# A change to a kernel

A Trainium2 kernel in raw Bass. Each change is traced through the code before it is run; then its result is given, and at the end why.

## The inputs

From the reference program:

~~~python
D_MODEL = 1024
BATCH = 1
SEQ = 1024
DEPTH = 1
GRID_W = 64
CTX_LEN = 256
HY_WIDTH = D_MODEL // 4
NA_HEAD_DIM = 64
NA_WIDTH = D_MODEL // 2
NA_HEADS = NA_WIDTH // NA_HEAD_DIM
LRU_WIDTH = D_MODEL // 4
LRU_BLOCKS = 4
MIX_WIDTH = HY_WIDTH + NA_WIDTH + LRU_WIDTH
IN_WIDTH = 3 * HY_WIDTH + 3 * NA_WIDTH + 2 * LRU_WIDTH
HY_ORDER = 2
HY_SHORT_CONV = 3
HY_BANDS = 16
HY_EMB = 2 * HY_BANDS + 1
HY_FILTER_HIDDEN = 64
HY_FAST_DECAY = 0.3
HY_SLOW_DECAY = 1.5
HY_DECAY_TARGET = 1e-2
NA_WIN_ROWS = 8
NA_WIN_COLS = 16
NA_COL_BLOCK = 16
NA_KEY_COLS = 32
LRU_CONV = 4
LRU_C = 8.0
D_FF = -(-8 * D_MODEL // (3 * 256)) * 256
RMS_EPS = 1e-6
NEG_INF = -1e30
kernel_name = 'hybrid_hyena_natten_rglru_diffusion_block'
~~~

The reference program's inputs, by name, type and shape:

~~~text
x: float32 [1, 1024, 1024]
c: float32 [1, 1024]
ctx: float32 [1, 256, 1024]
c_ctx: float32 [1024]
ada_w: float32 [1, 1024, 6144]
ada_b: float32 [1, 6144]
g_mix_pre: float32 [1, 1024]
g_mix_post: float32 [1, 1024]
g_ffn_pre: float32 [1, 1024]
g_ffn_post: float32 [1, 1024]
w_in: float32 [1, 1024, 2816]
w_out: float32 [1, 1024, 1024]
hy_conv_w: float32 [1, 3, 768]
hy_conv_b: float32 [1, 768]
hy_f_w1: float32 [1, 33, 64]
hy_f_b1: float32 [1, 64]
hy_f_w2: float32 [1, 64, 64]
hy_f_b2: float32 [1, 64]
hy_f_w3: float32 [1, 64, 1024]
hy_f_freq: float32 [1, 2, 64]
hy_bias: float32 [1, 2, 256]
na_rpb: float32 [1, 8, 15, 31]
lru_conv_w: float32 [1, 4, 256]
lru_conv_b: float32 [1, 256]
lru_wa: float32 [1, 2, 4, 64, 64]
lru_ba: float32 [1, 2, 256]
lru_wi: float32 [1, 2, 4, 64, 64]
lru_bi: float32 [1, 2, 256]
lru_lam: float32 [1, 2, 256]
ffn_w_gu: float32 [1, 1024, 5632]
ffn_w_down: float32 [1, 2816, 1024]
~~~

## The kernel

This version passes the check below. Parts that the changes do not touch are left out, as marked.

~~~python
import math
from contextlib import ExitStack
import numpy as np
import concourse.bass as bass
from concourse import mybir
F32 = mybir.dt.float32
F32R = mybir.dt.float32r
ALU = mybir.AluOpType
ACT = mybir.ActivationFunctionType
AX = mybir.AxisListType.X
ds = bass.ds
P = 128
D = 1024
SEQ = 1024
CTX = 256
KT = D // P
# ... lines 17 to 19 left out
HY = D // 4
# ... lines 21 to 31 left out
J_CTX, J_LAT, J_OUT, J_FFN = 0, 10, 54, 70
E_OUT, E_GU = 54, 70
RAD = 8
GRP = P // RAD
GU_JOBS, DOWN_JOBS = 2 * FT, 24
LRU_AFTER = (1, 3, 5, 7)
JOBS = J_FFN + 2 * (GU_JOBS + DOWN_JOBS)
def host_tables():
    t = np.arange(SEQ)
    i = np.arange(P)
    ang = np.pi * ((i[:, None] * (2 * i[None, :] + 1)) % 512) / 256
    c1 = np.stack([np.cos(ang), -np.sin(ang)], 1)
    mf = np.zeros((GRP, P, P))
    for g in range(P):
        q, G = g // GRP, g % GRP
        for j in range(RAD):
            f, sign = (g + 256 * j, 1.0) if j < 4 else (255 - g + 256 * (j - 4), -1.0)
            for b in range(RAD):
                psi = np.pi * ((b * (2 * f + 1)) % 4096) / 2048
                zre, zim, row = q * 16 + b, q * 16 + 8 + b, q * RAD + j
# ... lines 52 to 57 stand in the diff
    ang = np.float32(2 * math.pi) * tt[:, None] * bands[None, :]
    z = np.concatenate([tt[:, None], np.cos(ang), np.sin(ang)], 1).astype(np.float32).T
    deltas = np.abs(np.linspace(math.log(1e-2) / 0.3, math.log(1e-2) / 1.5, HY, dtype=np.float32))
    decay = np.exp(-tt[:, None] * deltas[None, :]).astype(np.float32)
    sel = np.zeros((32, GRID_W, GRID_W), np.float32)
    q = np.arange(GRID_W)
    start = np.clip(q - WIN_C // 2, 0, GRID_W - WIN_C)
    for kc in range(GRID_W):
        for qc in range(GRID_W):
            if start[qc] <= kc < start[qc] + WIN_C:
                sel[kc - qc + WIN_C - 1, kc, qc] = 1.0
            else:
                sel[31, kc, qc] = 1.0
    sel = np.concatenate([sel, sel], 2).reshape(32, GRID_W * P)
# ... lines 72 to 77 stand in the diff
        "ones": np.ones((P, P), np.float32),
    }
def units():
    out = []
    for r in range(0, ROWS, 2):
        k0 = min(max(r - WIN_R // 2, 0), ROWS - WIN_R)
        k1 = min(max(r + 1 - WIN_R // 2, 0), ROWS - WIN_R) + WIN_R
        if k1 - k0 > WIN_R:
            out.append((r, k0, k1 - k0, 14))
        else:
            out.append((r, k0, k1 - k0, k0 - r + 7 - 1))
    return out
UNITS = units()
def program(nc, A, out):
    ctx = ExitStack()
    with ctx:
        base = 16512
        def at(name, off, shape, dt=F32):
            return nc.alloc_sbuf_tensor_at(name, [P] + list(shape), dt, offset=base + off)
        def sem(name):
            return ctx.enter_context(nc.semaphore(name))
        P_HY, P_Q, P_KV, P_XG, H_, S_, SM = 24576, 49152, 65536, 116736, 124928, 157696, 206848
        arena = nc.alloc_sbuf_tensor("arena", [P, 212832 // 4], F32)
        raw = at("raw", 0, [2, D])
        w_hi = at("w_hi", 8192, [2, D], F32R)
        w_lo = at("w_lo", 16384, [2, D], F32R)
# ... lines 104 to 112 left out
        kacc = at("kacc", 106496, [D])
# ... lines 114 to 116 left out
        kabs = at("kabs", 16384, [2, D])
# ... lines 118 to 124 left out
        w3s = at("w3s", H_ + 20480, [D])
# ... lines 126 to 130 left out
        mprod = at("mprod", S_ + 4096, [D])
        macc = at("macc", S_ + 8192, [2, 2, P])
        ada0 = at("ada0", S_ + 12288, [4, D])
        dec = at("dec", S_ + 40960, [KT, HY])
        xin = at("xin", S_ + 32768, [2, D])
        xmod = at("xmod", S_ + 40960, [2, D])
        hb2_hi = at("hb2_hi", S_, [KT, HALF], F32R)
        hb2_lo = at("hb2_lo", S_ + 16384, [KT, HALF], F32R)
        xstat = at("xstat", S_ + 28672, [2, D])
        xsqr = at("xsqr", S_ + 36864, [D])
# ... lines 141 to 144 left out
        conv = at("conv", H_ + 24576, [2, SEQ])
        mf_t, ms_t, mi_t = at("mf_t", 0, [GRP, P]), at("ms_t", 8192, [GRP, P]), at("mi_t", 16384, [GRP, P])
        kspec = at("kspec", S_, [GRP, 2, HY])
        zt = at("zt", S_ + 32768, [GRP, HY])
        wt = at("wt", P_HY, [2 * RAD, HY])
        yb = at("yb", P_HY + 16384, [2, HY])
        wst = at("wst", P_HY + 18432, [3, HY])
        hyb = at("hyb", P_HY + 21504, [2, HY])
        hy0 = P_KV + 8 * 5120
        zs = at("zs", hy0, [4, 2, HY])
        prod = at("prod", hy0, [2, 2, HY])
        c1_t, c1i_t = at("c1_t", hy0 + 8192, [2, P]), at("c1i_t", hy0 + 9216, [2, P])
        zh = at("zh", H_ + 24576, [4, 2, HY])
        mix_hy = at("mix_hy", P_HY, [2, SEQ])
        bias = at("bias", H_, [HEADS, 23, GRID_W])
        A0 = H_ + 47104
        selt = at("selt", A0, [GRID_W, P])
        pr = at("pr", A0, [2, 832])
        pT = at("pT", A0 + 6656, [2, 7, P])
        qh, ql = at("qh", A0 + 13824, [SEQ], F32R), at("ql", A0 + 17920, [SEQ], F32R)
# ... lines 165 to 172 stand in the diff
        ada1 = at("ada1", P_HY + 14336, [2, D])
        x1 = at("x1", S_, [KT, SEQ])
        yo = [at("yo0", P_KV, [KT, HALF]), at("yo1", P_KV + 16384, [KT, HALF])]
        xr2 = at("xr2", P_HY + 8192, [4, D])
        yd = at("yd", S_ + 32768, [KT, HALF])
        hb3_hi = at("hb3_hi", S_ + 32768, [KT, HALF], F32R)
        hb3_lo = at("hb3_lo", P_KV + 32768, [KT, HALF], F32R)
        ysq = at("ysq", S_ + 2048, [HALF])
        yacc = at("yacc", S_ + 6144, [HALF])
        x1sq = at("x1sq", H_ + 16384, [KT, HALF])
        ost = at("ost", S_ + 32768, [4, D])
        a_hi = at("a_hi", P_HY, [FT, HALF], F32R)
        a_lo = at("a_lo", P_HY + 45056, [FT, HALF], F32R)
        F0 = P_HY + 90112
        g_t = at("g_t", F0, [HALF])
        sq = at("sq", F0, [2, HALF])
        a_f = at("a_f", F0 + 4096, [HALF])
        rstd = at("rstd", F0 + 6144, [HALF])
        nrm = at("nrm", F0 + 8192, [HALF])
        so = [SM]
        def small(name, shape):
            n = 4 * int(np.prod(shape))
            n = -(-n // 32) * 32
            t = at(name, so[0], shape)
            so[0] += n
            assert so[0] <= 212832 - 0, so[0]
            return t
        ident = small("ident", [P])
        ones = small("ones", [P])
        colA = small("colA", [96])
        colB = small("colB", [48])
# ... lines 204 to 209 stand in the diff
        gmix = small("gmix", [KT])
        gffn = small("gffn", [KT])
        ssq = small("ssq", [10])
        rx = small("rx", [10])
        lam = small("lam", [8, 4])
        hbias = small("hbias", [8])
        amax = small("amax", [2, 4])
        asum = small("asum", [2, 4])
        ps = ctx.enter_context(nc.psum_tensor("ps", [P, 8, 512], F32))
        raw_ld = [sem("raw_ld0"), sem("raw_ld1")]
        hi_done, lo_done, job_done, acc_free = sem("hi_done"), sem("lo_done"), sem("job_done"), sem("acc_free")
        ada_ld = [sem("ada_ld0"), sem("ada_ld1")]
        mix_ld = [sem(f"mix_ld{q}") for q in range(4)]
        mod_done, mod_rd = sem("mod_done"), sem("mod_rd")
        macc_ok, kspec_ld, nrm_ok, kh_ok = [sem(n) for n in ("macc_ok", "kspec_ld", "nrm_ok", "kh_ok")]
        ks_out = [sem("ks_out0"), sem("ks_out1")]
        spec = nc.dram_tensor("spec", (2, P, GRP, HY), F32, kind="Internal").ap()
        k_tab, k_s1, k_zs, kv_ps, kv_ok, k_acc = [sem(n) for n in ("k_tab", "k_s1", "k_zs", "kv_ps", "kv_ok", "k_acc")]
        k_out = [sem(f"k_out{r}") for r in range(4)]
        h_tab, f1_ps, f1_ev, f2_ps, p_ok, yb_ok, i1_ps, i1_ev, i2_ps, zh_ok, t2_ok = [
# ... lines 230 to 232 left out
        par_ld, flt_ld, dec_ld = sem("par_ld"), sem("flt_ld"), sem("dec_ld")
# ... lines 234 to 238 left out
        silt_ok, sil_ok, silp_ok = sem("silt_ok"), sem("sil_ok"), sem("silp_ok")
        f_ps, f_arg, f_sin = sem("f_ps"), sem("f_arg"), sem("f_sin")
        k_ps, k_dec, k_abs, k_eo, k_sum = [sem("k_" + n) for n in ("ps", "dec", "abs", "eo", "sum")]
# ... lines 242 to 249 left out
        st_free, st_ok, v_tp, v_ev, qk_done, mx_ok, exp_ok, t_done, pt_d, pt_a, pv_done, rec_ok, o_ok, ot_done, ot_free, modp, att_x = [
            sem(n) for n in ("st_free", "st_ok", "v_tp", "v_ev", "qk_done", "mx_ok", "exp_ok", "t_done", "pt_d",
                             "pt_a", "pv_done", "rec_ok", "o_ok", "ot_done", "ot_free", "modp", "att_x")]
# ... lines 253 to 261 left out
        w_in = A["w_in"][0].rearrange("(k p) n -> p k n", p=P)
        w_out = A["w_out"][0].rearrange("(k p) n -> p k n", p=P)
        w_gu = A["ffn_w_gu"][0].rearrange("(k p) n -> p k n", p=P)
        w_dn = A["ffn_w_down"][0].rearrange("(k p) n -> p k n", p=P)
        ada = A["ada_w"][0].rearrange("(k p) n -> p k n", p=P)
        x_tok = A["x"][0]
        c_tok = A["ctx"][0]
        BLOCKS = [(c_tok, 0, 2, 1, J_CTX, 10), (x_tok, 0, 4, 0, J_LAT, 22), (x_tok, 4, 4, 0, J_LAT + 22, 22)]
        TILES = [(src, t0 + t) for src, t0, cnt, _, _, _ in BLOCKS for t in range(cnt)]
        HB = [(hb_hi, hb_lo), (hb2_hi, hb2_lo), (hb_hi, hb_lo)]
        HS = [slice(0, HALF), slice(HALF, SEQ)]
        def mix_src(k, h):
            src = (mix_hy[:, k] if k < 2 else p_q[:, k - 2] if k < 6 else p_xg[:, k - 6])
            return src[:, HS[h]]
        def bias_ps(g, half):
            v = ps[64 * half:64 * half + 64, g % 4, 0:480].rearrange("p (j h r) -> p h r j", j=4, h=HEADS)
            return v[:, :, 1:15, :] if half == 0 else v[:, :, 0:14, :]
        def s_all(s):
            return ps[:, 2 * (s % 2):2 * (s % 2) + 2, :].rearrange("p a b -> p (a b)")
        @block.sync
# ... lines 282 to 287 stand in the diff
                src = r8(src)
                sp.dma_start(rowsA[off:off + src.shape[0], :], src).then_inc(par_ld, 16)
                off += src.shape[0]
            off = 0
            for name in ("hy_conv_w", "hy_conv_b", "lru_conv_w", "lru_conv_b", "lru_ba", "lru_bi", "lru_lam"):
                src = A[name][0] if len(A[name].shape) == 3 else A[name]
                for r in range(src.shape[0]):
                    v = r8(src[r])
                    sp.dma_start(rowsB[off:off + v.shape[0], :], v).then_inc(par_ld, 16)
                    off += v.shape[0]
            sp.dma_start(rowsC[0:1, 0:64], A["hy_f_b1"]).then_inc(par_ld, 16)
            sp.dma_start(rowsC[1:2, 0:64], A["hy_f_b2"]).then_inc(par_ld, 16)
            sp.dma_start(rowsC[2:4, 0:64], A["hy_f_freq"][0]).then_inc(par_ld, 16)
            sp.dma_start(zf[0:33, :], A["zfeat"]).then_inc(flt_ld, 16)
            sp.dma_start(w12[0:33, 0, :], A["hy_f_w1"][0]).then_inc(flt_ld, 16)
            sp.dma_start(w12[0:64, 1, :], A["hy_f_w2"][0]).then_inc(flt_ld, 16)
            sp.dma_start(w3s[0:64, :], A["hy_f_w3"][0]).then_inc(flt_ld, 16)
            sp.dma_start(dec[:], A["decay"]).then_inc(dec_ld, 16)
            sp.dma_start(c1_k[:].rearrange("p a n -> p (a n)"), A["c1"]).then_inc(k_tab, 16)
            sp.dma_start(mf_k[:].rearrange("p a n -> p (a n)"), A["mf"]).then_inc(k_tab, 16)
# ... lines 308 to 322 left out
            def ada_dma(dst, q, n, src, landed):
                if n is not None:
                    sp.wait_ge(mod_rd, n)
                sp.dma_start(dst[:, q, :].rearrange("p (k n) -> p k n", n=P), src).then_inc(landed[q], 16)
            def lru_w_dma():
                sp.wait_ge(l_zero, 1)
                for g, name in enumerate(("lru_wa", "lru_wi")):
                    for d in range(2):
                        for c in range(2):
                            for e in range(2):
                                sp.dma_start(l_w[64 * e:64 * e + 64, g * 4 + d * 2 + c, 64 * e:64 * e + 64],
                                             A[name][0, d, 2 * c + e]).then_inc(lw_ld, 16)
# ... lines 335 to 351 left out
            sp.dma_start(mf_t[:].rearrange("p a n -> p (a n)"), A["mf"]).then_inc(h_tab, 16)
            sp.dma_start(ms_t[:].rearrange("p a n -> p (a n)"), A["ms"]).then_inc(h_tab, 16)
            sp.dma_start(mi_t[:].rearrange("p a n -> p (a n)"), A["mi"]).then_inc(h_tab, 16)
            sp.wait_ge(l_done, 4)
            sp.dma_start(c1_t[:].rearrange("p a n -> p (a n)"), A["c1"]).then_inc(h_tab, 16)
            sp.dma_start(c1i_t[:].rearrange("p a n -> p (a n)"), A["c1i"]).then_inc(h_tab, 16)
# ... lines 358 to 364 left out
            for o in range(2):
# ... lines 366 to 371 left out
                if o == 0:
                    sp.wait_ge(c_ok, 6)
                    sp.dma_start(hyb[:].rearrange("p a b -> p (a b)"),
                                 A["hy_bias"].rearrange("a o c -> a (o c)").broadcast_to([P, 2 * HY])).then_inc(hyb_ld, 16)
# ... lines 376 to 385 left out
            sp.dma_start(rpbr[0:120, 0:31], A["na_rpb"][0].rearrange("h r c -> (h r) c")).then_inc(rp_ld, 16)
            sp.wait_ge(i1_ps, 32)
            sp.dma_start(selt[0:32, :, :], A["sel"].rearrange("j (k q) -> j k q", q=P)).then_inc(sel_ld, 16)
            sp.wait_ge(z_tp, 2)
            for b in range(2):
                ada_dma(ada1, b, 15 + b, ada[:, :, (16 + b) * P:(17 + b) * P], ada_ld)
            with sp.Fori(1, 16) as i:
                for b in range(2):
                    ada_dma(ada1, b, i * 2 + (15 + b), ada[:, :, ds((i * 2 + (16 + b)) * P, P)], ada_ld)
            sp.wait_ge(pv_done, 64)
            sp.wait_ge(mod_done, 50)
# ... lines 397 to 436 left out
        def _(act):
            def split(J, half, b):
# ... lines 439 to 441 left out
                act.activation(w_hi[:, b, :], raw[:, b, :], ACT.Copy).then_inc(hi_done, 1)
# ... lines 443 to 465 left out
            act.activation(sil_t[:], colA[:, 80:96], ACT.Tanh, scale=0.5).then_inc(silt_ok, 1)
# ... lines 467 to 471 left out
            def column_pass(n):
# ... lines 473 to 475 left out
                act.activation(zs_k[:, n % 4].rearrange("p a c -> p (a c)"), ps[:, n % 4, :], ACT.Copy).then_inc(k_zs, 1)
# ... lines 477 to 500 left out
            def tile_head(n, blk, t):
# ... lines 502 to 504 left out
                act.activation(HB[blk][0][:, :, t * P:(t + 1) * P],
                               xmod[:, n % 2, :].rearrange("p (k n) -> p k n", n=P), ACT.Copy).then_inc(x_hi, 1)
# ... lines 507 to 562 left out
            def channels_in(c):
                act.wait_ge(c_tp, c + 1)
                act.activation(tm[:, :, c // 2, (c % 2) * P:(c % 2) * P + P],
                               ps[:, 4 + 2 * (c % 2):6 + 2 * (c % 2), :].rearrange("p a (t n) -> p (a t) n", n=P),
                               ACT.Copy).then_inc(c_ev, 1)
            channels_in(0)
            channels_in(1)
            for o in range(2):
                for n in range(8):
# ... lines 572 to 575 left out
                    act.activation(zs[:, n % 4].rearrange("p a c -> p (a c)"), ps[:, n % 4, :], ACT.Copy).then_inc(f1_ev, 1)
# ... lines 577 to 579 left out
                for G in range(GRP):
# ... lines 581 to 584 left out
                    act.activation(wst[:, N % 3, :], ps[:, 2 + G % 2, 0:HY], ACT.Copy).then_inc(i1_ev, 1)
            for g in range(1, 16, 2):
                act.wait_ge(b_ps, g + 1)
                act.activation(bias[0:64, :, 0:14, 4 * g:4 * g + 4], bias_ps(g, 0), ACT.Copy)
                act.activation(bias[64:128, :, 0:14, 4 * g:4 * g + 4], bias_ps(g, 1), ACT.Copy).then_inc(b_eva, 1)
            act.wait_ge(b_evd, 8)
            act.wait_ge(b_eva, 8)
            act.activation(bias[64:128, :, 15:23, :], bias[64:128, :, 3:11, :], ACT.Copy).then_inc(b_eva, 1)
            with act.Fori(0, 4) as hp:
                act.wait_ge(st_free, hp + 1)
                act.wait_ge(cols_ok, 1)
                act.activation(vst[:], p_kv[:, ds(hp + 4, 1), :].rearrange("p a n -> p (a n)"), ACT.Copy).then_inc(vst_ok, 1)
                act.activation(kh[:], p_kv[:, ds(hp, 1), :].rearrange("p a n -> p (a n)"), ACT.Copy)
                act.activation(qh[:], p_q[:, ds(hp, 1), :].rearrange("p a n -> p (a n)"), ACT.Copy).then_inc(kh_ok, 1)
                act.wait_ge(v_tp, hp + 1)
                act.activation(vtm[:, 4:8, :], ps[:, 5, :].rearrange("p (a b) -> p a b", b=P), ACT.Copy)
                act.activation(vtm[:, 8:10, :], ps[:, 6, 0:256].rearrange("p (a b) -> p a b", b=P), ACT.Copy).then_inc(v_ev, 1)
                for s in range(17):
                    if s < 16:
                        L = UNITS[s // 2][2] * GRID_W
                        act.wait_ge(mx_ok, hp * 16 + (s + 1))
                        act.activation(pr[:, s % 2, 0:L], pr[:, s % 2, 0:L], ACT.Exp,
                                       bias=amax[:, s % 2, 2:3], accum_out=asum[:, s % 2, 0:1])
                        act.activation(pr[:, s % 2, L:L + CTX], s_all(s)[:, L:L + CTX], ACT.Exp,
                                       bias=amax[:, s % 2, 2:3], accum_out=asum[:, s % 2, 1:2]).then_inc(exp_ok, 1)
                    if s >= 1:
                        u = s - 1
# ... lines 612 to 617 stand in the diff
                            ins = act.activation(pT[0:64, u % 2, 6, :], ps[0:64, 6, 256:384], ACT.Copy)
                        ins.then_inc(pt_a, 1)
            act.wait_ge(ot_free, 34)
            def mix_heads(h, hi):
                for k in range(KT):
                    act.activation(hi[:, k, :], mix_src(k, h), ACT.Copy).then_inc(m_hi, 1)
            def evac_out(j):
                act.wait_ge(job_done, J_OUT + j + 1)
                act.activation(yo[j // 8][:, j % 8, :], ps[:, j % 2, :], ACT.Copy).then_inc(acc_free, 1)
            def root(N):
                act.wait_ge(n_var, N + 1)
                act.activation(nrm[:], nrm[:], ACT.Sqrt).then_inc(n_sqrt, 1)
            def h2_heads(h, ks):
                for k in ks:
                    act.wait_ge(n_h, KT * h + k + 1)
                    act.activation(hb_hi[:, k, :], sq[:, k % 2, :], ACT.Copy).then_inc(n_hh, 1)
            def x1_squares(ks):
                for k in ks:
                    act.wait_ge(n_x1, k + 1)
                    act.activation(x1sq[:, k, :], x1[:, k, HS[0]], ACT.Square).then_inc(n_sq, 1)
# ... lines 638 to 655 left out
            for h in range(2):
                J0 = J_FFN + h * (GU_JOBS + DOWN_JOBS)
                def gu_tile(i, mid=None):
# ... lines 659 to 666 left out
                    act.activation(a_hi[:, ds(i, 1), :].rearrange("p a c -> p (a c)"), a_f[:], ACT.Copy).then_inc(g_ah, 1)
# ... lines 668 to 687 left out
            for q in range(2, 4):
                act.wait_ge(o_tp, 4 + q + 1)
                act.activation(ost[:, q, :], ps[:, 2 * q:2 * q + 2, :].rearrange("p a b -> p (a b)"), ACT.Copy).then_inc(o_ea, 1)
# ... lines 691 to 766 left out
        def _(dve):
            class Chain:
# ... lines 769 to 774 left out
                def loop(self, i, per):
                    self.i, self.per, self.start = i, per, self.n
                def end(self, times):
                    assert self.n - self.start == self.per, (self.n - self.start, self.per)
                    self.n, self.i = self.start + self.per * times, None
            link = Chain()
            def evac(i, J, dst, scale=1.0):
                dve.wait_ge(job_done, J + 1)
                dve.tensor_scalar(dst, i, scale, None, ALU.mult).then_inc(acc_free, 1)
            for _ in range(2):
                dve.nop().then_inc(acc_free, 1)
                dve.nop().then_inc(dn_free, 1)
                dve.nop().then_inc(mod_done, 1)
                dve.nop().then_inc(ks_out[_], 16)
                dve.nop().then_inc(ot_free, 1)
            dve.nop().then_inc(modp, 1)
            dve.nop().then_inc(st_free, 1)
            dve.wait_ge(cols_ps, 1)
            dve.tensor_copy(colA[:], ps[:, 2, 0:96])
            dve.tensor_copy(colB[:, 0:46], ps[:, 2, 96:142])
            dve.tensor_copy(colC[0:64, :], ps[0:64, 2, 142:146]).then_inc(cols_ok, 1)
# ... lines 796 to 802 stand in the diff
                if layer == 1:
                    dve.wait_ge(f_sin, 1)
                link(dve.tensor_scalar(farg[0:64, :], z, colC[0:64, layer:layer + 1], colC[0:64, 2 + layer:3 + layer],
                                       ALU.add, ALU.mult))
                link(dve.tensor_scalar(fturn[0:64, :], farg[0:64, :], 1.0 / (2 * math.pi), MAGIC, ALU.mult, ALU.add))
                link(dve.tensor_scalar(fturn[0:64, :], fturn[0:64, :], MAGIC, None, ALU.subtract))
                for part in (TWO_PI_HEAD, TWO_PI_REST):
                    link(dve.scalar_tensor_tensor(farg[0:64, :], fturn[0:64, :], -part, farg[0:64, :], ALU.mult, ALU.add))
                dve.tensor_scalar(farg[0:64, :], farg[0:64, :], 3.1415925, -3.1415925, ALU.min, ALU.max).then_inc(f_arg, 1)
            dve.wait_ge(dec_ld, 16)
            for t in range(KT):
                s = t % 2
                dve.wait_ge(k_ps, t + 1)
                if t >= 2:
                    dve.wait_ge(k_abs, t - 1)
                for o in range(2):
                    link(dve.tensor_tensor(kt_[:, s, o], ps[:, 4 + 2 * s + o, :].rearrange("p (a b) -> p a b", a=2),
                                           dec[:, t:t + 1, :].broadcast_to([P, 2, HY]), ALU.mult))
                if t == 0:
                    link(dve.memset(kt_[0:1, s, :, 1, :], 0.0))
                dve.nop().then_inc(k_dec, 1)
# ... lines 824 to 834 left out
            def mod_products(tile, prod, cond):
                return dve.tensor_tensor(prod[:].rearrange("p (k n) -> p k n", n=P), tile.rearrange("p (k n) -> p k n", n=P),
                                         sil[:, cond, :].unsqueeze(2).broadcast_to([P, KT, P]), ALU.mult)
            def mod_reduce(prod, acc):
                return dve.tensor_reduce(acc, prod[:].rearrange("p (k n) -> p n k", n=P), axis=AX, op=ALU.add)
            dve.wait_ge(x_sq, 10)
            dve.tensor_scalar(rx[:], ssq[:], 1.0 / D, EPS, ALU.mult, ALU.add).then_inc(x_rs, 1)
            with dve.Fori(0, 4) as i:
                link.loop(i, 16)
                for q in range(4):
# ... lines 845 to 849 left out
                    dve.wait_ge(mod_done, i * 4 + (q + 1))
                    for cond in range(2):
                        link(mod_products(ada0[:, q, :], mprod, cond))
                        link(mod_reduce(mprod, macc[:, b, cond, :]))
                    dve.nop().then_inc(mod_rd, 1)
            link.end(4)
            dve.wait_ge(mod_done, 18)
# ... lines 857 to 905 left out
            dve.nop().then_inc(lam_d, 1)
# ... lines 907 to 940 left out
            for c in range(2):
# ... lines 942 to 952 left out
                dve.nop().then_inc(l_conv, 1)
# ... lines 954 to 957 left out
                for d in range(2):
# ... lines 959 to 980 left out
                    dve.nop().then_inc(l_done, 1)
            evac_to(22)
            def short_conv(c):
# ... lines 984 to 990 left out
                dve.nop().then_inc(c_ok, 1)
# ... lines 992 to 1026 left out
                add_direct(0)
                for bp in range(4):
                    if bp < 3:
                        add_direct(bp + 1)
                    dve.wait_ge(t2_ok, 4 * o + bp + 1)
                    dve.tensor_tensor(pair(bp, 0), zh[:, bp], pair(bp, 1 + o), ALU.mult).then_inc(z_ok, 1)
            link(dve.memset(rpbt[0:32, :], NEG))
            dve.wait_ge(rp_tp, 1)
            dve.tensor_copy(rpbt[0:31, :], ps[0:31, 2, 0:120]).then_inc(rp_ok, 1)
            for c in range(2):
                dve.wait_ge(z_tp, c + 1)
                dve.tensor_copy(mix_hy[:, c, :].rearrange("p (a b) -> p b a", b=RAD),
                                ps[:, 4 + 2 * c:6 + 2 * c, :].rearrange("p x (b a) -> p (x b) a", a=P)).then_inc(z_ev, 1)
            for g in range(0, 16, 2):
                dve.wait_ge(b_ps, g + 1)
                dve.tensor_copy(bias[0:64, :, 0:14, 4 * g:4 * g + 4], bias_ps(g, 0))
                dve.tensor_copy(bias[64:128, :, 0:14, 4 * g:4 * g + 4], bias_ps(g, 1)).then_inc(b_evd, 1)
            dve.wait_ge(b_evd, 8)
            dve.wait_ge(b_eva, 8)
            link(dve.tensor_copy(bias[0:64, :, 14:22, :], bias[0:64, :, 2:10, :]))
# ... lines 1047 to 1053 stand in the diff
                                            1.0, None, ALU.mult)
                link(ins)
                dve.wait_ge(kh_ok, hp + 1)
                dve.tensor_tensor(kl[:], p_kv[:, ds(hp, 1), :].rearrange("p a n -> p (a n)"), kh[:].bitcast(F32), ALU.subtract)
                link(dve.tensor_tensor(ql[:], p_q[:, ds(hp, 1), :].rearrange("p a n -> p (a n)"), qh[:].bitcast(F32), ALU.subtract))
                dve.nop().then_inc(st_ok, 1)
                dve.wait_ge(v_tp, hp + 1)
                dve.tensor_copy(vtm[:, 0:4, :], ps[:, 4, :].rearrange("p (a b) -> p a b", b=P)).then_inc(v_ev, 1)
                for s in range(19):
                    if 1 <= s <= 16:
                        u, e = s - 1, (s - 1) % 2
                        n = UNITS[u // 2][2] * GRID_W + CTX
                        dve.wait_ge(exp_ok, hp * 16 + (u + 1))
                        link(dve.tensor_tensor(asum[:, e, 2:3], asum[:, e, 0:1], asum[:, e, 1:2], ALU.add))
                        link(dve.reciprocal(asum[:, e, 3:4], asum[:, e, 2:3]))
                        dve.tensor_scalar(pr[:, e, 0:n], pr[:, e, 0:n], asum[:, e, 3:4], None, ALU.mult).then_inc(nrm_ok, 1)
                    if s >= 4 and s % 2 == 0:
                        qt = (s - 4) // 2
                        dve.wait_ge(pv_done, hp * 16 + (2 * qt + 2))
                        dve.tensor_scalar(p_q[:, ds(hp, 1), qt * P:(qt + 1) * P].rearrange("p a n -> p (a n)"),
                                          ps[:, 7, (qt % 2) * P:(qt % 2 + 1) * P], 1.0, None, ALU.mult).then_inc(ot_free, 1)
                    if s < 16:
                        _, _, kr, slot0 = UNITS[s // 2]
                        L, e = kr * GRID_W, s % 2
                        if s >= 2:
                            dve.wait_ge(t_done, hp * 16 + (s - 1))
                        dve.wait_ge(qk_done, hp * 16 + (s + 1))
                        dve.tensor_reduce(amax[:, e, 1:2], s_all(s)[:, L:L + CTX], axis=AX, op=ALU.max)
                        link(dve.tensor_tensor_reduce(out=pr[:, e, 0:L], in0=s_all(s)[:, 0:L],
                                                      in1=bst[e][:, slot0:slot0 + kr, :].rearrange("p a b -> p (a b)"),
                                                      scale=1.0, scalar=-3.0e38, op0=ALU.add, op1=ALU.max,
                                                      accum_out=amax[:, e, 0:1]))
                        dve.tensor_scalar(amax[:, e, 2:3], amax[:, e, 0:1], amax[:, e, 1:2], -1.0,
# ... lines 1087 to 1103 stand in the diff
            dve.wait_ge(modp, 5)
            link(dve.tensor_tensor(gmix[:], mod[:, 16:24, 0], colA[:, 8:16], ALU.mult))
            link(dve.tensor_tensor(gffn[:], mod[:, 40:48, 0], colA[:, 24:32], ALU.mult))
            link(dve.scalar_tensor_tensor(affn[:], mod[:, 32:40, 0], 1.0, colA[:, 16:24], ALU.add, ALU.mult))
            for k in range(5):
                dve.wait_ge(m_hi, k + 1)
                dve.tensor_tensor(hb_lo[:, k, :], mix_src(k, 0), hb_hi[:, k, :].bitcast(F32), ALU.subtract).then_inc(m_ld, 1)
            def add_square(v, k, acc, tmp):
                link(dve.tensor_tensor(acc[:] if k == 0 else tmp[:], v, v, ALU.mult))
                if k:
                    link(dve.tensor_tensor(acc[:], acc[:], tmp[:], ALU.add))
            def rstd_of(N):
                dve.wait_ge(n_ps, N + 1)
                dve.tensor_scalar(nrm[:], ps[:, 6, :], 1.0 / D, EPS, ALU.mult, ALU.add).then_inc(n_var, 1)
                dve.wait_ge(n_sqrt, N + 1)
                link(dve.reciprocal(rstd[:], nrm[:]))
            def add_mixed(h, ks):
                for k in ks:
                    T = KT * h + k
                    link(dve.scalar_tensor_tensor(a_f[:], yo[h][:, k, :], gmix[:, k:k + 1], rstd[:], ALU.mult, ALU.mult))
# ... lines 1124 to 1135 left out
            def add_ffn(h, ks):
                for k in ks:
                    link(dve.scalar_tensor_tensor(a_f[:], yd[:, k, :], gffn[:, k:k + 1], rstd[:], ALU.mult, ALU.mult))
                    link(dve.tensor_tensor(x1[:, k, HS[h]], a_f[:], x1[:, k, HS[h]], ALU.add))
                    if h == 1:
                        dve.nop().then_inc(n_fin, 1)
# ... lines 1142 to 1144 left out
            dve.nop().then_inc(n_sum, 1)
# ... lines 1146 to 1151 left out
            dve.nop().then_inc(n_sum, 1)
            rstd_of(1)
            ffn_input(0, range(KT))
            for h in range(2):
                J0, E0 = J_FFN + h * (GU_JOBS + DOWN_JOBS), E_GU + h * GU_JOBS
                def gu_tile(i):
# ... lines 1158 to 1163 left out
                    dve.nop().then_inc(g_a, 1)
# ... lines 1165 to 1167 left out
                    dve.nop().then_inc(g_al, 1)
                if h == 0:
# ... lines 1170 to 1173 left out
                    dve.nop().then_inc(n_sum, 1)
# ... lines 1175 to 1182 left out
                    dve.nop().then_inc(n_sum, 1)
                else:
# ... lines 1185 to 1189 left out
                    dve.nop().then_inc(n_fin, 1)
# ... lines 1191 to 1198 left out
                with dve.Fori(4, FT) as i:
                    link.loop(i - 4, 1)
# ... lines 1201 to 1214 left out
                    add_square(yd[:, k, :], k, nrm, a_f)
                dve.nop().then_inc(n_sum, 1)
            rstd_of(5)
            add_ffn(1, range(KT))
            for q in range(2):
                dve.wait_ge(o_tp, 4 + q + 1)
                dve.tensor_copy(ost[:, q, :], ps[:, 2 * q:2 * q + 2, :].rearrange("p a b -> p (a b)")).then_inc(o_ev, 1)
        @block.tensor
        def _(pe):
            def product(J, b, dst, rhs, nk=KT, start=True, stop=True, between=None, ready=None):
                pe.wait_ge(hi_done, J + 1)
                for k in range(nk):
                    if ready:
                        ready(k)
                    for n, x in enumerate(rhs(k)):
                        pe.matmul(dst, w_hi[:, b, k * P:(k + 1) * P], x, start=start and k == 0 and n == 0, stop=False)
                if between:
                    between()
                pe.wait_ge(lo_done, J + 1)
                for k in range(nk):
# ... lines 1235 to 1241 stand in the diff
            pe.transpose(ps[:, 2, 96:142], rowsB[0:46, :], ident[0:46, 0:46])
            pe.transpose(ps[0:64, 2, 142:146], rowsC[0:4, 0:64], ident[0:4, 0:4]).then_inc(cols_ps, 1)
            pe.wait_ge(flt_ld, 64)
            for j in range(2):
                ins = pe.matmul(ps[0:64, 4 + j, :], w12[0:33, 0, :], zf[0:33, j * 512:(j + 1) * 512], start=True, stop=True)
            ins.then_inc(f_ps, 1)
            pe.wait_ge(f_sin, 1)
            for j in range(2):
                ins = pe.matmul(ps[0:64, 6 + j, :], w12[0:64, 1, :], h1[0:64, j * 512:(j + 1) * 512], start=True, stop=True)
            ins.then_inc(f_ps, 1)
            pe.wait_ge(f_sin, 2)
            def taps(t):
                if t >= 2:
                    pe.wait_ge(k_dec, t - 1)
                for o in range(2):
                    ins = pe.matmul(ps[:, 4 + 2 * (t % 2) + o, :], h2f[0:64, t::KT],
                                    w3s[0:64, o * 512:(o + 1) * 512], start=True, stop=True)
                ins.then_inc(k_ps, 1)
            def columns(t):
# ... lines 1261 to 1276 left out
            for o in range(2):
                ins = pe.matmul(ps[:, 4 + o, :], ones[:], kacc[:, o * 512:(o + 1) * 512], start=True, stop=True)
# ... lines 1279 to 1289 left out
            def mod_sums(i):
                for b in range(2):
                    pe.wait_ge(mod_rd, i * 2 + (b + 1))
                    for cond in range(2):
                        ins = pe.matmul(ps[:, 7, i * 4 + 2 * b + cond:i * 4 + 2 * b + cond + 1], macc[:, b, cond, :], ones[:, 0:1], start=True, stop=True)
                    ins.then_inc(mod_done, 1)
# ... lines 1296 to 1416 left out
            with pe.Fori(0, 4) as hp:
                pe.wait_ge(vst_ok, hp + 1)
# ... lines 1419 to 1421 left out
                pe.wait_ge(st_ok, hp + 1)
                def scores(s):
                    e, (_, k0, kr, _) = s % 2, UNITS[s // 2]
                    if s >= 2:
                        pe.wait_ge(exp_ok, hp * 16 + (s - 1))
                    hh, qs = slice(64 * e, 64 * e + 64), slice((s // 2) * P, (s // 2 + 1) * P)
                    L, key0 = kr * GRID_W, CTX + k0 * GRID_W
                    parts = [(ps[:, 2 * e, :], key0, 512), (ps[:, 2 * e + 1, L - 512:L - 512 + CTX], 0, CTX)]
                    if L > 512:
                        parts.insert(1, (ps[:, 2 * e + 1, 0:L - 512], key0 + 512, L - 512))
                    for dst, a, w in parts:
                        for n, (q_, k_) in enumerate(((qh, kh), (qh, kl), (ql, kh))):
                            ins = pe.matmul(dst, q_[hh, qs], k_[hh, a:a + w], start=n == 0, stop=n == 2)
                    ins.then_inc(qk_done, 1)
                def turn(u):
                    e, kr = u % 2, UNITS[u // 2][2]
                    L = kr * GRID_W
                    if u == 0:
                        pe.wait_ge(v_ev, hp * 2 + 2)
                    pe.wait_ge(nrm_ok, hp * 16 + (u + 1))
                    for c in range(4):
# ... lines 1443 to 1448 stand in the diff
                        ins = pe.transpose(ps[0:64, 6, 256:384], pr[:, e, 512:576], ident[:])
                    ins.then_inc(t_done, 1)
                def values(u):
                    e, (_, k0, kr, _) = u % 2, UNITS[u // 2]
                    pe.wait_ge(pt_a, hp * 16 + (u + 1))
                    hh, qt = slice(64 * e, 64 * e + 64), u // 2
                    o_ = ps[64 * e:64 * e + 64, 7, (qt % 2) * P:(qt % 2 + 1) * P]
                    for c in range(4):
                        pe.matmul(o_, vtm[:, 2 + k0 // 2 + c, hh], pT[:, e, c, :], start=c == 0, stop=False)
                    if kr > WIN_R:
                        pe.matmul(o_, vtm[0:64, 2 + k0 // 2 + 4, hh], pT[0:64, e, 6, :], start=False, stop=False)
                    for c in range(2):
                        ins = pe.matmul(o_, vtm[:, c, hh], pT[:, e, 4 + c, :], start=False, stop=c == 1)
                    ins.then_inc(pv_done, 1)
                for s in range(18):
                    if s < 16:
                        scores(s)
                    if 1 <= s <= 16:
                        turn(s - 1)
                    if s >= 2 and s % 2 == 0:
                        pe.wait_ge(ot_free, hp * 8 + (s // 2 + 1))
                    if s == 2:
# ... lines 1471 to 1478 stand in the diff
            hb_of = lambda k: (hb_hi[:, k, :], hb_lo[:, k, :])
            def sum_over_features(N, acc):
                pe.wait_ge(n_sum, N + 1)
                pe.matmul(ps[:, 6, :], ones[:], acc[:], start=True, stop=True).then_inc(n_ps, 1)
            def x_turns(Ts):
                for T in Ts:
                    pe.wait_ge(xr_ld, 64 * (T // KT + 1))
                    if T >= 4:
                        pe.wait_ge(n_x1, T - 3)
                    k = T % KT
                    for q in range(4):
                        ins = pe.transpose(ps[:, 2 + T % 4, q * P:(q + 1) * P], xr2[:, q, k * P:(k + 1) * P], ident[:])
                    ins.then_inc(n_tp, 1)
            pe.wait_ge(ot_free, 34)
            pe.wait_ge(modp, 5)
            def project(i, ready=None):
                for b in range(2):
                    pe.wait_ge(acc_free, i * 2 + (E_OUT + b + 1))
                    product(i * 2 + (J_OUT + b), b, ps[:, b, :], hb_of, ready=ready if b == 0 else None)
            project(0, lambda k: pe.wait_ge(m_ld, k + 1) if k < 5 else pe.wait_ge(m_lo, k - 4))
            with pe.Fori(1, 4) as i:
# ... lines 1500 to 1570 left out
def kernel(**inputs):
# ... lines 1572 to 1574 left out
    arrays = {name: np.ascontiguousarray(inputs[name]) for name in _INS}
    arrays.update(host_tables())
    aps = {}
    for name, a in arrays.items():
        aps[name] = nc.dram_tensor(f"in_{name}", a.shape, mybir.dt.from_np(a.dtype), kind="ExternalInput").ap()
    out = nc.dram_tensor("out_y", (1, SEQ, D), F32, kind="ExternalOutput").ap()
# ... lines 1581 to 1583 left out
~~~

## The check

Each version is built for the chip and then run in the instruction-level simulator with its race detector on. The run must end, and the outputs must be finite and agree with the reference within bounds. A version can fail by a data race, a semaphore race, a deadlock, NaN or inf, wrong values, a read of memory that it has not written, or a refusal by the build. The simulator fills memory that was never written with NaN and refuses most reads of bytes that still belong to an earlier tile.

## Change 1, to the kernel above

~~~diff
--- before.py
+++ after.py
@@ -52,6 +52,9 @@
                 mf[G, zre, row], mf[G, zim, row] = np.cos(psi), sign * np.sin(psi)
                 mf[G, zre, 64 + row], mf[G, zim, 64 + row] = -np.sin(psi), sign * np.cos(psi)
     ms = np.concatenate([-mf[:, :, 64:], mf[:, :, :64]], 2)
+    selc = np.zeros((P, 2))
+    for r in range(4):
+        selc[32 * r, 0], selc[32 * r + 1, 1] = 1.0, 1.0
     rows = lambda m: np.ascontiguousarray(m.transpose(1, 0, 2).reshape(P, GRP * P).astype(np.float32))
     tt = t.astype(np.float32) / np.float32(SEQ)
     bands = np.arange(1, 17, dtype=np.float32)
@@ -72,6 +75,7 @@
     return {
         "c1": np.ascontiguousarray(c1.reshape(P, 2 * P).astype(np.float32)),
         "c1i": np.ascontiguousarray(c1.transpose(2, 1, 0).reshape(P, 2 * P).astype(np.float32)),
+        "selc": np.ascontiguousarray(selc.astype(np.float32)),
         "mf": rows(mf), "ms": rows(ms), "mi": rows(mf.transpose(0, 2, 1)), "zfeat": np.ascontiguousarray(z),
         "decay": np.ascontiguousarray(decay.reshape(P, KT, HY)),
         "sel": np.ascontiguousarray(sel), "ident": np.eye(P, dtype=np.float32),
@@ -165,8 +169,7 @@
         kh, kl = at("kh", A0 + 22016, [ALL], F32R), at("kl", A0 + 27136, [ALL], F32R)
         bst = [at("bst0", 0, [23, GRID_W]), at("bst1", 5888, [23, GRID_W])]
         vst = at("vst", 11776, [ALL])
-        mprod1 = at("mprod1", 16896, [D])
-        macc1 = at("macc1", 20992, [2, P])
+        arow1 = at("arow1", 20992, [2, P])
         vtm = at("vtm", P_HY + 8192, [10, P])
         rpbt = at("rpbt", P_HY + 13312, [120])
         rpbr = at("rpbr", S_ + 8192, [32])
@@ -204,6 +207,8 @@
         colC = small("colC", [4])
         sil = small("sil", [2, KT])
         sil_t = small("sil_t", [16])
+        silp = small("silp", [KT, 32])
+        selc = small("selc", [2])
         mod = small("mod", [48, 2])
         amix = small("amix", [KT, 2])
         affn = small("affn", [KT])
@@ -282,6 +287,7 @@
         def _(sp):
             sp.dma_start(ident[:], A["ident"]).then_inc(par_ld, 16)
             sp.dma_start(ones[:], A["ones"]).then_inc(par_ld, 16)
+            sp.dma_start(selc[:], A["selc"]).then_inc(par_ld, 16)
             r8 = lambda ap: ap.rearrange("(k p) -> k p", p=P)
             off = 0
             for src in [A[n][0] for n in ("g_mix_pre", "g_mix_post", "g_ffn_pre", "g_ffn_post", "ada_b", "c")] + [A["c_ctx"]]:
@@ -612,6 +618,8 @@
                         if u >= 2:
                             act.wait_ge(pv_done, hp * 16 + (u - 1))
                         act.wait_ge(t_done, hp * 16 + (u + 1))
+                        if u % 2:
+                            act.activation(arow1[:, u // 2 % 2, :], ps[:, 6, 384:512], ACT.Copy)
                         act.activation(pT[:, u % 2, 0:4, :], ps[:, 4 + u % 2, :].rearrange("p (a b) -> p a b", b=P), ACT.Copy)
                         ins = act.activation(pT[:, u % 2, 4:6, :], ps[:, 6, 0:256].rearrange("p (a b) -> p a b", b=P), ACT.Copy)
                         if UNITS[u // 2][2] > WIN_R:
@@ -796,7 +804,9 @@
             dve.wait_ge(cols_ok, 1)
             dve.wait_ge(silt_ok, 1)
             link(dve.scalar_tensor_tensor(sil_t[:], sil_t[:], 1.0, colA[:, 80:96], ALU.add, ALU.mult))
-            dve.tensor_scalar(sil[:].rearrange("p a b -> p (a b)"), sil_t[:], 0.5, None, ALU.mult).then_inc(sil_ok, 1)
+            link(dve.tensor_scalar(sil[:].rearrange("p a b -> p (a b)"), sil_t[:], 0.5, None, ALU.mult))
+            link(dve.memset(silp[:], 0.0))
+            dve.tensor_copy(silp[:, :, 0:2], sil[:].rearrange("p a k -> p k a")).then_inc(sil_ok, 1)
             for layer in range(2):
                 dve.wait_ge(f_ps, layer + 1)
                 z = ps[0:64, 4 + 2 * layer:6 + 2 * layer, :].rearrange("p a b -> p (a b)")
@@ -1047,7 +1057,7 @@
             dve.wait_ge(b_eva, 9)
             dve.wait_ge(b_ok, 1)
             with dve.Fori(0, 4) as hp:
-                link.loop(hp, 58)
+                link.loop(hp, 50)
                 for e in range(2):
                     ins = dve.tensor_scalar(bst[e][:].rearrange("p a b -> p (a b)"),
                                             bias[:].rearrange("p h a b -> p h (a b)")[:, ds(hp * 2 + e, 1), :].rearrange("p o n -> p (o n)"),
@@ -1087,17 +1097,6 @@
                                           ALU.max, ALU.mult).then_inc(mx_ok, 1)
                         if s == 15:
                             dve.nop().then_inc(st_free, 1)
-                    if s % 2 == 1 and s < 16:
-                        j = s // 2
-                        dve.wait_ge(ada_ld[j % 2], hp * 64 + 16 * (j // 2 + 1))
-                        link(mod_products(ada1[:, j % 2, :], mprod1, 0))
-                    elif 2 <= s <= 16:
-                        j = s // 2 - 1
-                        if j >= 2:
-                            dve.wait_ge(mod_done, hp * 8 + (16 + 2 + j - 1))
-                        mod_reduce(mprod1, macc1[:, j % 2, :]).then_inc(mod_rd, 1)
-                        dve.wait_ge(mod_rd, hp * 8 + (16 + j + 1))
-                        dve.nop().then_inc(macc_ok, 1)
                 link.end(4)
                 dve.wait_ge(mod_done, hp * 8 + 26)
                 dve.tensor_tensor(mod[:, ds(hp * 8 + 16, 8), 0], ps[:, 7, 384:392], colA[:, ds(hp * 8 + 48, 8)], ALU.add).then_inc(modp, 1)
@@ -1235,7 +1234,7 @@
                     ins = pe.matmul(dst, w_lo[:, b, k * P:(k + 1) * P], rhs(k)[0], start=False, stop=stop and k == nk - 1)
                 ins.then_inc(job_done, 1)
                 return ins
-            npar = 2 + 7 + sum(A[n].shape[1] if len(A[n].shape) == 3 else 1 for n in
+            npar = 3 + 7 + sum(A[n].shape[1] if len(A[n].shape) == 3 else 1 for n in
                                ("hy_conv_w", "hy_conv_b", "lru_conv_w", "lru_conv_b", "lru_ba", "lru_bi", "lru_lam")) + 3
             pe.wait_ge(par_ld, 16 * npar)
             pe.transpose(ps[:, 2, 0:96], rowsA[0:96, :], ident[0:96, 0:96])
@@ -1443,6 +1442,13 @@
                         pe.transpose(ps[:, 4 + e, c * P:(c + 1) * P], pr[:, e, c * P:(c + 1) * P], ident[:])
                     if u >= 1:
                         pe.wait_ge(pt_a, hp * 16 + u)
+                    if u % 2:
+                        j = u // 2
+                        pe.wait_ge(ada_ld[j % 2], hp * 64 + 16 * (j // 2 + 1))
+                        for k in range(KT):
+                            ins = pe.matmul(ps[32 * (k % 4):32 * (k % 4) + 32, 6, 384:512], silp[:, k, :],
+                                            ada1[:, j % 2, k * P:(k + 1) * P], start=k < 4, stop=k >= 4)
+                        ins.then_inc(mod_rd, 1)
                     for c in range(2):
                         ins = pe.transpose(ps[:, 6, c * P:(c + 1) * P], pr[:, e, L + c * P:L + (c + 1) * P], ident[:])
                     if L > 512:
@@ -1471,8 +1477,8 @@
                         pe.wait_ge(modp, hp + 1)
                     if s >= 3 and s % 2 == 1:
                         j = (s - 3) // 2
-                        pe.wait_ge(macc_ok, hp * 8 + (j + 1))
-                        pe.matmul(ps[:, 7, 384 + j:385 + j], macc1[:, j % 2, :], ones[:, 0:1],
+                        pe.wait_ge(pt_a, hp * 16 + (s - 1))
+                        pe.matmul(ps[:, 7, 384 + j:385 + j], arow1[:, j % 2, :], selc[:, 0:1],
                                   start=True, stop=True).then_inc(mod_done, 1)
                     if s >= 2:
                         values(s - 2)
~~~

### Trace

1. Hunks in order.
 - Host: builds `selc` [128,2], ones at rows 32r (col 0) and 32r+1 (col 1), and adds it to the returned tables.
 - SBUF: `mprod1` and `macc1` go; `arow1` [2,128] stands at 20992.
 - `small`: adds `silp` [8,32] and `selc` [2].
 - SP: one more DMA on `par_ld`.
 - ACT: at odd u, copies `ps[:, 6, 384:512]` to `arow1`.
 - DVE: `sil` is linked, `silp` is zeroed and filled, and `sil_ok` moves to the copy.
 - DVE attention loop: link count 58 to 50; the product/reduce branch with its `ada_ld`, `mod_done`, `mod_rd` waits and `macc_ok` increments is removed.
 - PE: `npar` has 3 for 2; `turn` at odd u gains eight matmuls into bank 6 and increments `mod_rd`; the column matmul waits on `pt_a` and reads `arow1` and `selc`.

2. Space of `small`, with 212832 - 206848 = 5984 bytes available. ident 512, ones 512, colA 384, colB 192, colC 32, sil 64, sil_t 64, silp 1024, selc 32, mod 384, amix 64, affn 32, gmix 32, gffn 32, ssq 64, rx 64, lam 128, hbias 32, amax 32, asum 32: 3712. The assert holds. `arow1` spans 20992 to 22016, the bytes of `macc1`, above `vst` (ends 16896) and below `P_HY`.

3. `par_ld`. Increments: ident, ones and selc make 3, then 6+1 row groups, the rowsB rows and 3 rowsC. `npar = 3 + 7 + ... + 3` matches. PE waits for the full count, so `selc` has landed before any PE use. `A["selc"]` comes through `arrays.update(host_tables())`. Any other wait on `par_ld` is in lines left out.

4. Who fills `silp`? `link(dve.memset(silp[:], 0.0))`, then `tensor_copy(silp[:, :, 0:2], ...)`, with `link` between the overlapping writes and after `sil`. The source `p a k -> p k a` is [128,8,2], as is the destination. PE reads it much later: DVE's `f_arg` increment follows in the same strict FIFO, ACT's sine follows `f_arg`, and PE waits `f_sin`. Columns 2..31 are zero, hence no unwritten operand.

5. Arithmetic. Stationary `silp[:, k, :]` is [128,32]; moving is `ada1[:, j % 2, k*P:(k+1)*P]` [128,128]; output is [32,128] at partition 32*(k%4). k=0 and 4 land at 0, k=3 and 7 at 96. Row 32r then holds the condition-0 sum for k=r and r+4. With `arow1` stationary and `selc[:, 0:1]` moving, rows 0, 32, 64, 96 are added: the full sum over k and p, as the old products and `ones` gave.

6. Do four open groups in one bank spoil one another? `start=k < 4`: each start clears bits of bank 6 in the quadrants its output writes, which is one quadrant of 32 partitions; the Trainium skill's PSUM page states that groups in different quadrants of one bank are independent. So k=1 does not clear k=0's bits, and k=4..7 add. The following transposes in bank 6 touch columns 0:256 or 256:384, after the sums are complete. They may clear bits but not the data at 384:512. Bits on the other columns were left by finished transposes, nothing more.

7. Is the output legal? Start partitions 0, 32, 64 and 96 with M=32; the TensorE page admits these column tiles. The row span is a full 128, so there is no conflict of row tiles. All operands are fp32, and the output is 512 bytes in one bank. A builder assert against 96 is not shown, so this remains a residual doubt only.

8. Bank 6 between PE and ACT. For u=1, hp=0: `pe.wait_ge(pt_a, 1)` lies before the matmuls, so ACT's bank 6 reads for u=0 are done. ACT's new copy at u=1 comes after `t_done` 2, which the last transpose carries; matmuls complete in program order. The copy precedes the ACT instruction that increments `pt_a` to 2 in the FIFO, and `turn(2)` waits for 2 before writing bank 6. Middle, hp=1 u=7: `pt_a` 23, then `t_done` 24. Last, u=15: the next head's transposes into bank 6 follow `vst_ok`, which ACT issues after its u=15 work, and `turn(0)` waits `v_ev`. No collision appears.

9. `arow1` read after write: column j runs at s=2j+3 and waits `pt_a` hp*16+2j+2, exactly u=2j+1's completion. s=3 waits 2; s=17 waits 16, j=7. Write after read: ACT writes slot j%2 again at u=2j+1 after `t_done` 2j+2; column j-2 was issued at s=2j-1, before `turn(2j+1)` at s=2j+2. Closed. PE's pull-ahead of weights cannot pass a sequencer wait standing in front of the instruction.

10. `ada1` slots. Tile T waits `mod_rd` 15+T; the count after the first part is 16 from DVE (4 trips by 4), then PE adds one per tile. T=2 waits 17, meaning tile 0 consumed; T=31 waits 46, meaning tile 29 consumed. PE waits `ada_ld[j % 2]` at hp*64+16*(j//2+1): 16 for j=0, 64 for j=6, 80 at hp=1 j=0. Each slot has one load in flight. Do two incrementing engines mix? The visible `mod_sums` makes PE wait on `mod_rd` before going on; its call sites are left out, but the attention trips follow DVE work after those increments anyway, through `st_ok`.

11. The removed waits: `mod_rd` and `mod_done` on DVE guarded `macc1`, now gone. `macc_ok` has no printed waiter in the loop. `link.loop(hp, 50)`: 1 for `ins`, 1 for `ql`, 32 for asum, 16 for the tensor reduce, total 50. The assert holds.

12. Deadlock? ACT u=15 needs `pv_done` 14 (values(13), s=15) and `t_done` 16 (s=16); PE at s=17 then gets `pt_a` 16. DVE's `mod_done` hp*8+26: 18 plus 8 columns. SP needs only `mod_rd`. At hp=1, `modp` 2 comes after DVE reads the columns; PE waits for it at s=2 before bank 7 is written. No cycle.

13. Bank 7. Column writes at odd s come after the even-s wait `ot_free` hp*8+(s//2+1), which covers the last DVE copy. DVE's `mod` read follows `pv_done` 16, hence after values(15). Unaltered in substance.

14. Later tenants of these bytes: `w_lo` (16384 to 24576) overlaps `arow1`, but SP waits `mod_done` 50 = 18+32 before it goes on, after the last column read. Earlier, `mi_t` overlaps: PE reads it ahead of the first `t_done`, which ACT awaits.

15. Weighing: no fault was found. The riskiest access is the ACT read of `ps[:, 6, 384:512]` against PE writes, closed by `pe.wait_ge(pt_a, hp * 16 + u)` and the `t_done` wait. The remaining doubt is the builder's view of output partition 96. The forecast is that the version will pass.

Verdict before the run: it passes the check (chance of passing: 84 in 100).

### Result

The version passed the check. It also gave the right result on a Trainium2 chip.

## Why change 1 passed

A near version failed with a data race:

~~~text
PsumBankConflict: PSUM bank conflict (core 0): Activation READ(ps) and the earlier PE WRITE(ps) both use PSUM bank 7, partitions 0-31, and nothing orders them: the earlier instruction is PE instruction #1832 and engine Activation is only synchronized with PE instructions through #1820.
Prior Instruction I-6381 :  PE Matmult out=[dt.float32@ps_set+3584:[[4096, 64], [1, 128]]] in=[dt.float32@pT_118_set+640:[[1792, 128], [1, 128]], dt.float32@vtm_127_set+128:[[1280, 128], [1, 64]]] start_tensor_calc=False stop_tensor_calc=True tile_size=(128, 64) tile_position=(0, 0)  update:S[pv_done]++1
[cut]
~~~

From that version to this one:

~~~diff
--- before.py
+++ after.py
@@ -614,10 +614,4 @@
                         act.activation(pr[:, s % 2, L:L + CTX], s_all(s)[:, L:L + CTX], ACT.Exp,
                                        bias=amax[:, s % 2, 2:3], accum_out=asum[:, s % 2, 1:2]).then_inc(exp_ok, 1)
-                    if s >= 2 and s % 2 == 0:
-                        j = s // 2 - 1
-                        act.wait_ge(mod_rd, hp * 8 + (16 + j + 1))
-                        if j >= 2:
-                            act.wait_ge(mod_done, hp * 8 + (16 + 2 + j - 1))
-                        act.activation(arow1[:, j % 2, :], ps[:, 7, 256:384], ACT.Copy).then_inc(macc_ok, 1)
                     if s >= 1:
                         u = s - 1
@@ -625,4 +619,6 @@
                             act.wait_ge(pv_done, hp * 16 + (u - 1))
                         act.wait_ge(t_done, hp * 16 + (u + 1))
+                        if u % 2:
+                            act.activation(arow1[:, u // 2 % 2, :], ps[:, 6, 384:512], ACT.Copy)
                         act.activation(pT[:, u % 2, 0:4, :], ps[:, 4 + u % 2, :].rearrange("p (a b) -> p a b", b=P), ACT.Copy)
                         ins = act.activation(pT[:, u % 2, 4:6, :], ps[:, 6, 0:256].rearrange("p (a b) -> p a b", b=P), ACT.Copy)
@@ -1447,4 +1443,11 @@
                     if u >= 1:
                         pe.wait_ge(pt_a, hp * 16 + u)
+                    if u % 2:
+                        j = u // 2
+                        pe.wait_ge(ada_ld[j % 2], hp * 64 + 16 * (j // 2 + 1))
+                        for k in range(KT):
+                            ins = pe.matmul(ps[32 * (k % 4):32 * (k % 4) + 32, 6, 384:512], silp[:, k, :],
+                                            ada1[:, j % 2, k * P:(k + 1) * P], start=k < 4, stop=k >= 4)
+                        ins.then_inc(mod_rd, 1)
                     for c in range(2):
                         ins = pe.transpose(ps[:, 6, c * P:(c + 1) * P], pr[:, e, L + c * P:L + (c + 1) * P], ident[:])
@@ -1475,16 +1478,7 @@
                     if s >= 3 and s % 2 == 1:
                         j = (s - 3) // 2
-                        pe.wait_ge(macc_ok, hp * 8 + (j + 1))
+                        pe.wait_ge(pt_a, hp * 16 + (s - 1))
                         pe.matmul(ps[:, 7, 384 + j:385 + j], arow1[:, j % 2, :], selc[:, 0:1],
                                   start=True, stop=True).then_inc(mod_done, 1)
-                    if s % 2 == 1 and s < 16:
-                        j = s // 2
-                        pe.wait_ge(ada_ld[j % 2], hp * 64 + 16 * (j // 2 + 1))
-                        if j:
-                            pe.wait_ge(macc_ok, hp * 8 + j)
-                        for k in range(KT):
-                            ins = pe.matmul(ps[32 * (k % 4):32 * (k % 4) + 32, 7, 256:384], silp[:, k, :],
-                                            ada1[:, j % 2, k * P:(k + 1) * P], start=k < 4, stop=k >= 4)
-                        ins.then_inc(mod_rd, 1)
                     if s >= 2:
                         values(s - 2)
~~~

The riskiest access is ACT's new copy of the row sums out of PSUM, because PE keeps writing that bank. The rule comes from the PSUM page: two engines on one bank and quadrant need an order, even at disjoint columns. The message applies it to bank 7, partitions 0-31.

The near version put the sums at `ps[:, 7, 256:384]`. ACT waited there on `mod_rd` and, for j >= 2, on `mod_done`, which counts an earlier column matmul. `values` writes `ps[64 * e:64 * e + 64, 7, ...]` and increments `pv_done`, and at even s no PE wait held its matmuls behind ACT's copy: PE waited on `macc_ok` only at odd s. The message names PE #1832, a write to bank 7 with `pv_done`, while ACT is synchronized only through #1820. It does not print ACT's instruction; the `arow1` copy is the only ACT read of bank 7 in the attention loop, where that PE write stands, and the diff removes it.

This version puts the sums at `ps[:, 6, 384:512]`. PE writes them in `turn` after `pe.wait_ge(pt_a, hp * 16 + u)`, so ACT has finished reading bank 6 for the previous u. ACT copies only after `act.wait_ge(t_done, hp * 16 + (u + 1))`, and the copy stands before the instruction that increments `pt_a`. The next `turn` waits for that count; after u=15 the column matmul at s=17 does. The existing handshake of bank 6 thus covers the new read, and bank 7 is left to PE and DVE, ordered by `pv_done`, `ot_free` and `modp`.

The trace in hindsight. The forecast was right. Step 8 decided it: `pt_a` and `t_done` fence bank 6 on both sides of the copy; recounted, hp=1 u=7 waits `pt_a` 23 and `t_done` 24. Steps 6 and 13 close the bits and bank 7.

The recounts agree: 3712 of 5984 bytes, 50 links, `mod_done` 50 = 18+32, `mod_rd` 46 for tile 31.

Step 9's words "cannot pass a sequencer wait" are a guess. Steps 3 and 10 leaned on left-out lines, as each said. The pass settles step 7's doubt about output partition 96.

To carry over. When a change gives another engine a PSUM read, check every later write to that bank and quadrant for a wait on that read, including writes to other columns; a wait on the producing matmul alone does not hold back the next one.
